# A change to a kernel

A Trainium2 kernel in raw Bass. Each change is traced through the code before it is run; then its result is given, and at the end why.

## The inputs

From the reference program:

~~~python
D_MODEL = 1024
BATCH = 1
SEQ = 256
DEPTH = 1
BRANCH_WIDTH = D_MODEL // 2
N_BRANCH = 3
ATT_HEADS = 4
ATT_HEAD_DIM = BRANCH_WIDTH // (2 * ATT_HEADS)
ATT_V_DIM = 2 * ATT_HEAD_DIM
ROPE_THETA = 10000.0
Q_BLOCK = 128
HY_WIDTH = BRANCH_WIDTH
HY_ORDER = 2
HY_SHORT = 3
HY_BANDS = 16
HY_EMB = 1 + 2 * HY_BANDS
HY_FILTER_HIDDEN = 64
HY_FAST_DECAY = 0.3
HY_SLOW_DECAY = 1.5
HY_TARGET = 1e-2
HY_SHIFT = 0.05
CF_WIDTH = BRANCH_WIDTH
CF_KERNEL = 31
Q_COLS = ATT_HEADS * 2 * ATT_HEAD_DIM
K_COLS = ATT_HEADS * 2 * ATT_HEAD_DIM
V_COLS = ATT_HEADS * ATT_V_DIM
HY_COLS = (HY_ORDER + 1) * HY_WIDTH
CF_COLS = 2 * CF_WIDTH
GATE_COLS = N_BRANCH * D_MODEL
IN_COLS = Q_COLS + K_COLS + V_COLS + HY_COLS + CF_COLS + GATE_COLS
N_EXPERTS = 32
TOP_K = 4
EXPERT_FF = D_MODEL
SWIGLU_LIMIT = 7.0
SWIGLU_ALPHA = 1.702
EPS = 1e-6
kernel_name = 'hybrid_parallel_diffattn_hyena_conformer_moe'
~~~

The reference program's inputs, by name, type and shape:

~~~text
x: float32 [1, 256, 1024]
c: float32 [1, 1024]
norm1_g: float32 [1, 1024]
norm2_g: float32 [1, 1024]
w_ada: float32 [1, 1024, 6144]
b_ada: float32 [1, 6144]
w_in: float32 [1, 1024, 7168]
b_in: float32 [1, 7168]
q_norm_g: float32 [1, 64]
k_norm_g: float32 [1, 64]
lam_q1: float32 [1, 64]
lam_k1: float32 [1, 64]
lam_q2: float32 [1, 64]
lam_k2: float32 [1, 64]
subln_g: float32 [1, 128]
hy_conv_w: float32 [1, 3, 1536]
hy_conv_b: float32 [1, 1536]
hf_w1: float32 [1, 33, 64]
hf_b1: float32 [1, 64]
hf_w2: float32 [1, 64, 64]
hf_b2: float32 [1, 64]
hf_w3: float32 [1, 64, 64]
hf_b3: float32 [1, 64]
hf_freq: float32 [1, 64]
hf_w4: float32 [1, 64, 2048]
hy_bias: float32 [1, 2, 512]
cf_dw_w: float32 [1, 31, 512]
cf_dw_b: float32 [1, 512]
cf_ln_g: float32 [1, 512]
cf_ln_b: float32 [1, 512]
w_branch: float32 [1, 3, 512, 1024]
w_out: float32 [1, 1024, 1024]
w_router: float32 [1, 1024, 32]
b_router: float32 [1, 32]
w_gu: float32 [1, 32, 1024, 2048]
b_gu: float32 [1, 32, 2048]
w_down: float32 [1, 32, 1024, 1024]
b_down: float32 [1, 32, 1024]
~~~

## The kernel

This version passes the check below. Parts that the changes do not touch are left out, as marked.

~~~python
import math
from contextlib import ExitStack
import numpy as np
import concourse.bass as bass
from concourse import mybir
P = 128
D = 1024
SEQ = 256
TT = SEQ // P
KT = D // P
W = 512
WT = W // P
# ... lines 13 to 32 left out
FAR = 4096.0
F32 = mybir.dt.float32
I32 = mybir.dt.int32
U32 = mybir.dt.uint32
ALU = mybir.AluOpType
ACT = mybir.ActivationFunctionType
AX_X = mybir.AxisListType.X
V_ADA, V_N1, V_BIN, V_SUB, V_DWB, V_LNG, V_LNB, V_C, V_HYB = 0, 16, 24, 68, 69, 73, 77, 81, 89
NET_Z = 2 * W
NET_W = NET_Z + SEQ
NET_B = NET_W + 3 * HF_HID
NET_COLS = NET_B + 4
PI_A, PI_B, PI_C = 6.28125, 0.0019350051879882812, 3.0199159819e-07
# ... lines 46 to 56 stand in the diff
    jobs += [(f"hyT{g}{t}", "act") for g in range(3) for t in range(TT)]
    jobs += [(f"u0{m}", "dve") for m in (0, 2, 1, 3)] + [("q0", "dve"), ("q1", "dve"), ("mean", "dve")]
    jobs += [("inv00", "dve"), ("inv01", "dve"), ("var", "dve"), ("k0", "dve"), ("k1", "dve")]
    jobs += [(f"u1{m}", "dve") for m in (0, 2, 1, 3)] + [("v0", "dve"), ("v1", "dve")]
    jobs += [("inv10", "dve"), ("inv11", "dve"), ("gate0", "act"), ("zT0", "act"), ("zT1", "act")]
    jobs += [(f"qkT{j}{t}", "act") for j in range(2) for t in range(TT)] + [("gate1", "act")]
    for h in range(HEADS + 2):
        if h < HEADS:
            jobs += [(f"score{h}{c}", "act") for c in range(2)]
        if h:
            jobs += [(f"gate{h + 1}", "act")]
        if h > 1:
            jobs += [(f"o{h - 2}", "dve")]
        if 0 < h <= HEADS:
            jobs += [(f"aT{h - 1}", "act")]
    jobs += [("gate7", "act"), ("gate8", "act"), ("oT0", "act"), ("oT1", "act")]
    jobs += [(f"gate{i}", "act") for i in range(9, 12)]
    jobs += [(f"merge{n}{m}", "dve") for n in range(3) for m in range(4)]
    jobs += [(f"adab{i}", "act") for i in range(8)]
    jobs += [(f"out{t}{c}", "dve") for t in range(TT) for c in range(2)]
    jobs += [(f"h2T{t}{c}", "act") for t in range(TT) for c in range(2)]
    jobs += [("partial", "act"), ("logits", "dve"), ("rank", "dve")]
    return jobs
JOBS = front_jobs()
# ... lines 81 to 87 stand in the diff
ORDINAL = {}
# ... lines 89 to 95 stand in the diff
_gates = [("in", c, f"gate{2 * i + 1}") for i, c in enumerate(GATE_CHUNKS)]
_ada = [("ada", 4 + i, i + 1) for i in range(8)]
_branch = [("branch", n, f"merge{n}3") for n in range(3)]
CHUNKS += _gates[0:2] + _ada[0:2] + _gates[2:3] + _ada[2:3] + _gates[3:4] + _ada[3:4] + _gates[4:5]
CHUNKS += _ada[4:6] + _gates[5:6] + _branch[0:1] + _ada[6:7] + _branch[1:2] + _ada[7:8] + _branch[2:3]
CHUNKS += [("wout", i, "out11") for i in range(2)]
CHUNK_NO = {(kind, i): n for n, (kind, i, _) in enumerate(CHUNKS)}
NF = len(CHUNKS)
MISC = [("gather_a0", "act"), ("gather_a1", "act"), ("turn_a", "act"), ("hidT_a0", "act"), ("hidT_a1", "act")]
MISC += [("gather_b0", "act"), ("add_a0", "dve"), ("gather_b1", "act")]
MISC += [(f"add_a{i}", "dve") for i in (1, 2, 3)]
MISC += [("turn_b", "act"), ("hidT_b0", "act"), ("hidT_b1", "act")]
# ... lines 108 to 124 left out
    def wait(self, n=None):
        self.eng.wait_ge(self.sem, self.n if n is None else n)
class LoopSteps:
    def __init__(self, eng, sem, before):
        self.eng, self.sem, self.before, self.n = eng, sem, before, 0
# ... lines 130 to 132 left out
    def wait(self):
        self.eng.wait_ge(self.sem, self.before + self.n)
BODY_STEPS = 4
def build_layer(nc, a, out):
    ctx = ExitStack()
    with ctx:
        def sb(name, shape, dt=F32):
            return ctx.enter_context(nc.sbuf_tensor(f"{name}_sb", shape, dt))
        def sem(name):
            return ctx.enter_context(nc.semaphore(name))
        bank = [ctx.enter_context(nc.psum_tensor(f"bank{i}", [P, 512], F32)) for i in range(8)]
# ... lines 144 to 152 left out
        area_2 = sb("area_2", [P, 5120])
# ... lines 154 to 163 left out
        before = sb("before", [P, P])
        flag = sb("flag", [P, 1], I32)
        def view(area, start, shape):
            n = math.prod(shape)
            v = area[:, start:start + n]
            if len(shape) == 1:
                return v
            names = "abcd"[:len(shape)]
            return v.rearrange(f"p ({' '.join(names)}) -> p {' '.join(names)}",
                               **dict(zip(names[1:], shape[1:])))
        hT = view(area_h, 0, [KT, SEQ])
        merged = hT
        w4 = view(area_1, 0, [2, W])
        w4s = view(area_4, 0, [2, W])
        x_n = view(area_2, 2560, [TT, D])
        hy_in = view(area_1, 0, [HY_T, SEQ + 2])
        hy_cv = view(area_6, 0, [HY_T, SEQ])
        dft_f = view(area_7, 0, [TT, 768])
        dft_i = view(area_7, 1536, [4, SEQ])
        gates = [view(area_7, 0, [KT, SEQ]), view(area_1, 0, [KT, SEQ]), view(area_1, 2048, [KT, SEQ])]
        w_router = view(area_7, 2048, [KT, EXPERTS])
# ... lines 185 to 190 stand in the diff
        hy = view(area_3, 0, [3, TT, W])
        hy_tmp = view(area_3, 3072, [2, W])
        qkT = view(area_3, 0, [2, HEADS, SEQ])
        prob = view(area_3, 2048, [2, 2, TT, SEQ])
        part = view(area_1, 2048, [4, 512])
        ysp = view(area_4, 0, [4, W])
        br_hy = view(area_4, 0, [WT, SEQ])
        br_at = view(area_4, 1024, [WT, SEQ])
        x = view(area_5, 0, [TT, D])
        cf_in = view(area_5, 0, [WT, SEQ + TAPS - 1])
        cf_cv = view(area_5, WT * (SEQ + TAPS - 1), [4, SEQ])
        cf_sq = view(area_5, 0, [WT, SEQ])
        ln_ms, ln_rt, ln_r, ln_t = (area_5[:, i * SEQ:(i + 1) * SEQ] for i in range(4))
        attT = view(area_5, 0, [2, TT, SEQ])
        att = view(area_5, 1024, [TT, W])
        window = view(area_6, 512, [TT, W])
        qkv = view(area_6, 0, [3, TT, W])
        xT = view(area_2, 0, [KT, 2 * SLOTS])
        gate_s = view(area_2, 1024, [FF])
# ... lines 210 to 212 left out
        h2 = view(area_3, 0, [TT, D])
        h2T = hT
        hidT = view(area_2, 2048, [KT, P])
        y_s = view(area_2, 3072, [D])
# ... lines 217 to 224 left out
        norm2_gain = view(area_3, 2048, [D])
        squares = view(area_2, 0, [W])
        chosen = view(area_2, 1024, [TT, TOPK, EXPERTS])
        chosen_w = view(area_2, 1280, [TT, TOPK, EXPERTS])
        cond, cond_sig = small[:, 0:8], small[:, 8:16]
# ... lines 230 to 248 left out
        chosen_n = view(area_2, 2048, [EXPERTS])
        part_logit = view(area_2, 1664, [SEQ])
        mask = view(area_2, 1536, [TT, EXPERTS])
        logit = view(area_2, 1600, [TT, EXPERTS])
        tile_sums = view(area_5, TT * D, [EXPERTS + 4])
# ... lines 254 to 256 left out
        cond_rep = view(area_h, 1472, [KT, 32])
# ... lines 258 to 263 left out
        hy_bias = view(area_8, 0, [2, W])
        br_cf = view(area_8, 0, [WT, SEQ])
        products_ready = sem("products_ready")
# ... lines 267 to 269 left out
        ada_summed = sem("ada_summed")
# ... lines 271 to 275 left out
        window_landed = sem("window_landed")
# ... lines 277 to 291 left out
        cond_ready = sem("cond_ready")
        xn_ready = sem("xn_ready")
# ... lines 294 to 339 left out
        def slot_of(kind, i):
            return ring[:, CHUNK_NO[kind, i] % WEIGHT_SLOTS, :]
        def wait_chunk(eng, kind, i):
            n = CHUNK_NO[kind, i]
            eng.wait_ge(slot_landed[n % WEIGHT_SLOTS], 16 * (n // WEIGHT_SLOTS + 1))
        def wait_emptied(eng, name):
            eng.wait_ge(emptied[EMPTIED_BY[name]], ORDINAL[name])
        def open_bank(pe, name):
            n = JOB[name]
            before_it = before_in_bank(BANK[n], n)
            if before_it is not None:
                wait_emptied(pe, before_it)
            return bank[BANK[n]]
        def product(eng, name):
# ... lines 354 to 368 stand in the diff
        def moe_chunk_landed(b, c):
            return moe_landed[SLOT_OF[PAIR_CHUNKS * b + c]]
        def wait_moe_chunk(eng, i, b, c):
            n = PAIR_CHUNKS * b + c
            eng.wait_ge(moe_chunk_landed(b, c), i * (16 * SLOT_OF.count(SLOT_OF[n]))
                        + 16 * SLOT_OF[:n + 1].count(SLOT_OF[n]))
        def moe_bank(name):
            return bank[6 + MISC_NO[name] % 2]
        def open_misc(pe, i, name):
            n = MISC_NO[name]
            prev = MISC[n - 2][0]
            by = MISC_BY[prev]
# ... lines 381 to 391 left out
        def _(sp):
            sp.dma_start(filter_net, a["filter_net"]).then_inc(mlp_landed, 16)
            sp.dma_start(vec[:, :, :], a["columns"].rearrange("p (i j) -> p i j", j=P)).then_inc(vec_landed, 16)
            def load_chunk(n):
                kind, i, _ = CHUNKS[n]
                if n >= WEIGHT_SLOTS:
                    wait_freed(n - WEIGHT_SLOTS)
                sp.dma_start(slot_view(kind, i), chunk_source(kind, i))\
                    .then_inc(slot_landed[n % WEIGHT_SLOTS], 16)
            def wait_freed(n):
                user = CHUNKS[n][2]
                if isinstance(user, str):
                    sp.wait_ge(products_ready, JOB[user] + 1)
# ... lines 405 to 413 stand in the diff
            load_chunk(4)
            sp.dma_start(dft_i, a["dft_i"].rearrange("(t p) m -> p t m", p=P)).then_inc(hyena_landed, 16)
            sp.dma_start(hy_bias, a["hy_bias"][0:1].to_broadcast([P, 2, W])).then_inc(hyena_landed, 16)
            for n in range(5, NF):
                load_chunk(n)
            def wait_used(i, b, c):
                if c < 7:
                    sp.wait_ge(weights_used, i * 20 + 10 * b + c + 1)
                elif c == 7:
                    sp.wait_ge(gate_up_done, i * 4 + 2 * b + 2)
                elif c < 11:
                    sp.wait_ge(weights_used, i * 20 + 10 * b + c)
                else:
                    sp.wait_ge(y_done, i * 4 + 2 * b + 2)
# ... lines 428 to 434 left out
            def load_moe(b, c, j):
# ... lines 436 to 443 left out
                sp.dma_start(dst, src).then_inc(moe_chunk_landed(b, c), 16)
# ... lines 445 to 453 left out
            def one_pass(p, first=False):
                i0 = p * BODIES
                for n in range(MOE_SLOTS):
                    if not first:
                        wait_slot(i0, n)
                    elif n < 4:
                        wait_freed(NF + n - WEIGHT_SLOTS)
                    elif n == 4:
                        sp.wait_ge(merge_done, 1)
                    elif n in (6, 7):
                        wait_freed(NF + n - 2 - WEIGHT_SLOTS)
                    elif n == 8:
                        sp.wait_ge(products_ready, JOB["partial"] + 1)
                    load_moe(n // PAIR_CHUNKS, n % PAIR_CHUNKS, 0)
                with sp.Fori(0, BODIES - 1) as j:
# ... lines 469 to 471 left out
            sp.wait_ge(flag_ready, 1)
            over = sp.value_load(flag[0:1, 0:1], min_val=0, max_val=SEQ)
            with sp.If(over > SLOTS):
                with sp.Fori(1, PASSES) as p:
                    one_pass(p)
            sp.wait_ge(out_ready, 1)
            for t in range(TT):
                sp.dma_start(out[0, t * P:(t + 1) * P, :], x[:, t, :]).then_inc(stored, 16)
            sp.wait_ge(stored, 16 * TT)
        @block.gpsimd
        def _(pool):
# ... lines 483 to 499 left out
            pool.wait_ge(products_ready, JOB["hyT21"] + 1)
            for t in range(TT):
                pool.dma_start(qkv[:, :, t, :], a["b_in"][0:1, 0:3 * W].rearrange("o (j m) -> o j m", m=W)
                               .to_broadcast([P, 3, W])).then_inc(attn_landed, 16)
# ... lines 504 to 506 left out
            pool.wait_ge(products_ready, JOB["inv11"] + 1)
# ... lines 508 to 513 left out
            pool.dma_start(area_2[0:1, D:5 * D], a["b_ada"][0:1, 2 * D:6 * D]).then_inc(mod_bias_landed, 16)
            pool.wait_ge(products_ready, JOB["oT1"] + 1)
            pool.dma_start(x[:, :, :], a["x"][0].rearrange("(t p) m -> p t m", p=P))\
                .then_inc(x_again_landed, 16)
            pool.dma_start(norm2_gain, a["norm2_g"].to_broadcast([P, D])).then_inc(gain2_landed, 16)
            for g in range(4):
                pool.dma_start(bias_gu[32 * g:32 * g + 32, :], a["b_experts"][:, g * 512:(g + 1) * 512])\
                    .then_inc(bias_landed, 16)
            for g in range(2):
                pool.dma_start(bias_down[32 * g:32 * g + 32, :], a["b_experts"][:, (4 + g) * 512:(5 + g) * 512])\
                    .then_inc(bias_landed, 16)
        @block.tensor
        def _(pe):
            def job(name):
                return open_bank(pe, name)
            def end(ins):
# ... lines 530 to 545 stand in the diff
                    col, s = parts[j]
                    b = job(f"spectrum{o}{j}")
                    for t in range(TT):
                        ins = pe.matmul(b[:, :], dft_f[:, t, col:col + P], filt[:, t, o, s, :],
                                        start=t == 0, stop=t == TT - 1)
                    end(ins)
            def mlp(n):
                b = job(f"mlp{n}")
                w, x_in = mlp_w[:, n, :], mlp_y[0:HF_HID, 3, :]
                if n == 0:
                    w, x_in = mlp_w[0:HF_EMB, 0, :], zT[:, :]
                else:
                    pe.wait_ge(sin_done, n)
                for half in range(2):
                    ins = pe.matmul(b[half * HF_HID:(half + 1) * HF_HID, 0:SEQ], w, x_in, start=True, stop=True)
                end(ins)
            mlp(0)
            mlp(1)
            ada(0)
            mlp(2)
            ada(1)
            pe.wait_ge(sin_done, 3)
            pe.wait_ge(w4_summed, 1)
            for s in range(2):
                for t in range(TT):
                    for o in range(2):
                        b = job(f"filter{o}{s}{t}")
# ... lines 573 to 585 stand in the diff
                    for t in range(TT):
                        c = (2 * i + kk) * P
                        ins = pe.transpose(b[:, (kk * TT + t) * P:(kk * TT + t + 1) * P],
# ... lines 589 to 595 stand in the diff
                for m in range(4):
                    c = 4 * i + m
# ... lines 598 to 607 stand in the diff
                wait_chunk(pe, kind, i)
                for m in range(2):
                    for k in range(KT):
                        ins = pe.matmul(b[:, m * SEQ:(m + 1) * SEQ], w[:, k, (m0 + m) * P:(m0 + m + 1) * P],
                                        hT[:, k, :], start=k == 0, stop=k == KT - 1)
                end(ins)
            def token_major(name, i, t):
                b = job(name)
                w = slot_view("in", i)
                wait_chunk(pe, "in", i)
                for k in range(KT):
                    ins = pe.matmul(b[:, :], hT[:, k, t * P:(t + 1) * P], w[:, k, :],
                                    start=k == 0, stop=k == KT - 1)
                end(ins)
            wait_emptied(pe, "xT2")
            wait_emptied(pe, "xT3")
# ... lines 624 to 630 left out
            spectrum(1, 0, 5)
            for g in range(3):
                pe.wait_ge(hy_conv_done, WT * (g + 1))
                for t in range(TT):
                    b = job(f"hyT{g}{t}")
# ... lines 636 to 638 left out
                    end(ins)
            def to_frequency(o):
                for m in (0, 2, 1, 3):
                    b = job(f"u{o}{m}")
# ... lines 643 to 645 left out
                    end(ins)
            def to_time(o):
                pe.wait_ge(spectra_mixed, 2 * o + 2)
                for t in range(TT):
                    b = job(f"inv{o}{t}")
# ... lines 651 to 653 left out
                    end(ins)
# ... lines 655 to 658 left out
            b = job("mean")
# ... lines 660 to 662 left out
            end(ins)
            pe.wait_ge(hyena_landed, 32)
            to_time(0)
            b = job("var")
# ... lines 667 to 669 left out
            end(ins)
# ... lines 671 to 681 left out
            for i in range(2):
                b = job(f"zT{i}")
# ... lines 684 to 688 left out
                end(ins)
            for j in range(2):
                for t in range(TT):
                    b = job(f"qkT{j}{t}")
# ... lines 693 to 695 left out
                    end(ins)
            gate(1)
            wait_emptied(pe, "qkT11")
            def scores(h):
                for c in range(2):
                    b = job(f"score{h}{c}")
# ... lines 702 to 705 left out
                    end(ins)
            def turn_weights(h):
                b = job(f"aT{h}")
# ... lines 709 to 713 left out
                end(ins)
            def attend(h):
                b = job(f"o{h}")
# ... lines 717 to 722 left out
                end(ins)
# ... lines 724 to 732 left out
            gate(7)
            gate(8)
            pe.wait_ge(o_ready, 1)
            for i in range(2):
                b = job(f"oT{i}")
                for m in range(2):
                    for t in range(TT):
                        c = (2 * i + m) * P
                        ins = pe.transpose(b[:, (m * TT + t) * P:(m * TT + t + 1) * P],
                                           att[:, t, c:c + P], ident[:, :])
                end(ins)
            for i in range(9, 12):
# ... lines 745 to 751 stand in the diff
                wait_chunk(pe, "branch", n)
                for mp in range(4):
                    b = job(f"merge{n}{mp}")
                    for m in range(2):
                        c = (2 * mp + m) * P
                        for k in range(WT):
                            ins = pe.matmul(b[:, m * SEQ:(m + 1) * SEQ], w[:, k, c:c + P],
                                            branch[:, k, :], start=k == 0, stop=k == WT - 1)
                    end(ins)
            wait_emptied(pe, "oT1")
            merge(0, br_at)
            wait_emptied(pe, "zT1")
# ... lines 764 to 771 left out
            for t in range(TT):
                for c in range(2):
                    b = job(f"out{t}{c}")
                    for k in range(KT):
                        w = slot_view("wout", k // WT)
                        ins = pe.matmul(b[:, :], merged[:, k, t * P:(t + 1) * P],
                                        w[:, k % WT, c * W:(c + 1) * W], start=k == 0, stop=k == KT - 1)
                    end(ins)
            def misc_end(ins):
                ins.then_inc(misc_done, 1)
            def gather(i, s, b, g):
                o = open_misc(pe, i, f"gather_{s}{g}")
                for kk in range(4):
                    c = (4 * g + kk) * P
                    for t in range(TT):
                        ins = pe.matmul(o[:, kk * P:(kk + 1) * P], h2[:, t, c:c + P],
# ... lines 788 to 792 left out
            def gate_bias(i, p, b):
                pe.wait_ge(bias_sel_made, 2 * i + p + b + 1)
                pe.wait_ge(gate_up_read, i * 4 + 4 + 2 * b)
                for n in range(4):
                    pe.matmul(bank[n][:, :], select_rows(b, n), bias_gu[32 * n:32 * n + 32, :],
                              start=True, stop=False, skip_group_check=True)
            def router():
                for n in range(4):
                    wait_emptied(pe, before_in_bank(n, len(JOBS)))
                pe.wait_ge(bias_landed, 16 * 6)
                gate_bias(0, 0, 0)
                for t in range(TT):
                    for c in range(2):
                        b = job(f"h2T{t}{c}")
                        pe.wait_ge(h2_ready, 2 * t + c + 1)
                        for k in range(4):
                            ins = pe.transpose(b[:, k * P:(k + 1) * P], h2[:, t, c * W + k * P:c * W + (k + 1) * P],
                                               ident[:, :])
                        end(ins)
                b = job("partial")
                pe.wait_ge(router_landed, 32)
                for t in range(TT):
                    for k in range(KT):
# ... lines 816 to 818 left out
                        ins = pe.matmul(b[32 * g:32 * g + 32, t * P:(t + 1) * P], w_router[:, k, :],
                                        h2T[:, k, t * P:(t + 1) * P], start=k < 4, stop=k >= 4,
                                        skip_group_check=True)
                end(ins)
                b = job("logits")
# ... lines 824 to 828 left out
                end(ins)
                b = job("rank")
                pe.wait_ge(mask_ready, 1)
                both = mask.rearrange("p t e -> p (t e)")
                pe.matmul(b[:, 0:2 * EXPERTS], before[:, :], both, start=True, stop=True, skip_group_check=True)
                pe.matmul(b[:, EXPERTS:2 * EXPERTS], ones[:, :], mask[:, 0, :], start=False, stop=True,
                          skip_group_check=True)
                end(pe.matmul(b[:, 64:64 + 2 * EXPERTS], ones[:, :], both, start=True, stop=True,
                              skip_group_check=True))
            def gate_up(i, b, p):
# ... lines 839 to 842 left out
                for k in range(KT):
# ... lines 844 to 853 left out
                    for n in (0, 2, 1, 3):
                        for e in range(2):
                            r = slice(e * SLOTS, (e + 1) * SLOTS)
                            ins = pe.matmul(bank[n][r, :], xT[:, k, r],
                                            w[:, e, n * 512:(n + 1) * 512],
                                            start=False, stop=k == KT - 1, skip_group_check=True)
                        if k == KT - 1 and n in (2, 3):
                            ins.then_inc(gate_up_done, 1)
                    if k < KT - 1:
# ... lines 863 to 878 left out
            def down_bias(i, b):
                pe.wait_ge(y_read, i * 4 + 4 + 2 * b)
                for n in range(2):
                    pe.matmul(bank[4 + n][:, :], select_rows(b, n), bias_down[32 * n:32 * n + 32, :],
                              start=True, stop=False, skip_group_check=True)
            def down(i, b, s):
                for ch in range(4):
# ... lines 886 to 891 left out
                    for n in range(2):
                        for kk in range(2):
                            k = 2 * ch + kk
                            for e in range(2):
                                r = slice(e * SLOTS, (e + 1) * SLOTS)
                                ins = pe.matmul(bank[4 + n][r, :], hidT[:, k, e * SLOTS:(e + 1) * SLOTS],
                                                w[:, e, kk, n * 512:(n + 1) * 512],
                                                start=False, stop=k == KT - 1, skip_group_check=True)
# ... lines 900 to 903 left out
            def scatter(i, s, b, n):
# ... lines 905 to 907 left out
                misc_end(pe.matmul(o[:, :], turned[:, t * P:(t + 1) * P], y_s[:, c * W:(c + 1) * W],
                                   start=True, stop=True))
            def body(i, p, last=False):
                for b, s in enumerate("ab"):
# ... lines 912 to 917 left out
                    elif not last:
# ... lines 919 to 935 left out
        def _(act):
            step = Steps(act, act_step)
            def out_of(name, ins):
                ins.then_inc(emptied["act"], 1)
            def copy_out(name, dst, cols=None):
                b = product(act, name)
                out_of(name, act.activation(dst, b[:, 0:cols] if cols else b[:, :], ACT.Copy))
            def root(n, dst, src):
                act.wait_ge(sqrt_asked, n)
                act.activation(dst, src, ACT.Sqrt).then_inc(sqrt_done, 1)
            act.wait_ge(vec_landed, 16)
            act.activation(cond_sig, vec[:, 0, V_C:V_C + KT], ACT.Sigmoid).then_inc(sig_ready, 1)
            def sine(n):
                act.wait_ge(sin_asked, n)
# ... lines 950 to 958 stand in the diff
                    .then_inc(x_squared, 1)
            root(1, x_rt, x_ms)
            act.wait_ge(r_ready, 1)
            act.wait_ge(x_squared, TT)
            for t in range(TT):
# ... lines 964 to 973 stand in the diff
                act.activation(hT[:, 2 * i, :], b[:, 0:SEQ], ACT.Identity,
                               bias=shift1[:, 2 * i:2 * i + 1], scale=n1_gain[:, 2 * i:2 * i + 1])
# ... lines 976 to 982 stand in the diff
                b = product(act, f"cg{i}")
                for m in range(2):
                    c = 2 * i + m
                    bias = V_BIN + HY_T + WT + c
                    ins = act.activation(cf_cv[:, c, :], b[:, m * SEQ:(m + 1) * SEQ], ACT.Sigmoid,
                                         bias=vec[:, 0, bias:bias + 1])
                out_of("", ins)
            for i in range(6):
                b = product(act, f"hy{i}")
                for m in range(2):
                    c = 2 * i + m
                    ins = act.activation(hy_in[:, c, 1:SEQ + 1], b[:, m * SEQ:(m + 1) * SEQ], ACT.Identity,
                                         bias=vec[:, 0, V_BIN + c:V_BIN + c + 1])
                out_of("", ins)
            for j in range(5):
                copy_out(f"spectrum1{j}", spectra[:, 1, j, :])
            for g in range(3):
                for t in range(TT):
                    copy_out(f"hyT{g}{t}", hy[:, g, t, :])
            def gate_out(i):
                b = product(act, f"gate{i}")
                for m in range(2):
                    c = 2 * i + m
                    bias = V_BIN + HY_T + 2 * WT + c
                    ins = act.activation(gates[c // KT][:, c % KT, :], b[:, m * SEQ:(m + 1) * SEQ],
# ... lines 1008 to 1013 left out
            for i in range(2):
                copy_out(f"zT{i}", br_hy[:, 2 * i:2 * i + 2, :].rearrange("p m s -> p (m s)"))
            for j in range(2):
                for t in range(TT):
                    b = product(act, f"qkT{j}{t}")
# ... lines 1019 to 1026 left out
            for h in range(HEADS + 2):
                if h < HEADS:
                    for c in range(2):
                        act.wait_ge(max_ready, 2 * h + c + 1)
                        b = product(act, f"score{h}{c}")
# ... lines 1032 to 1038 left out
                if 0 < h <= HEADS:
                    if h == 1:
                        act.wait_ge(br_cf_ready, 1)
                    if h > 2:
                        act.wait_ge(products_ready, JOB[f"o{h - 3}"] + 1)
                    b = product(act, f"aT{h - 1}")
# ... lines 1045 to 1049 left out
            for i in range(2):
                b = product(act, f"oT{i}")
# ... lines 1052 to 1061 left out
            for i in range(8):
                copy_out(f"adab{i}", mod_half(i))
            for t in range(TT):
                root(6 + t, g2_rt[:, t:t + 1], g2_ms[:, t:t + 1])
            for t in range(TT):
                for c in range(2):
                    b = product(act, f"h2T{t}{c}")
                    out_of("", act.activation(h2T[:, 4 * c:4 * c + 4, t * P:(t + 1) * P],
                                              b[:, :].rearrange("p (k s) -> p k s", k=4), ACT.Copy))
            copy_out("partial", part_logit, SEQ)
# ... lines 1072 to 1102 left out
        def _(dve):
            step = Steps(dve, dve_step)
            emptied_here = Steps(dve, emptied["dve"])
# ... lines 1106 to 1119 left out
            for n in range(3):
                b = product(dve, f"mlp{n}")
                emptied_here(dve.tensor_scalar(y, b[:, 0:SEQ], hf_col[:, n:n + 1], hf_col[:, 3:4],
                                               ALU.add, ALU.mult))
                emptied_here.wait()
# ... lines 1125 to 1132 left out
                if n == 0:
                    dve.wait_ge(vec_landed, 16)
                    dve.wait_ge(sig_ready, 1)
                    step(dve.tensor_tensor(cond, vec[:, 0, V_C:V_C + KT], cond_sig, ALU.mult))
                    step.wait()
                    dve.tensor_copy(cond_rep[:, :, :], cond.rearrange("p (k o) -> p k o", o=1)
                                    .to_broadcast([P, KT, 32])).then_inc(cond_ready, 1)
                    step(dve.tensor_scalar(sub_gain, vec[:, 0, V_SUB:V_SUB + 1], 1.0 - LAM_INIT, None, ALU.mult))
                    step(dve.tensor_tensor(w4s[:, 0, :], w4[:, 0, :], w4[:, 1, :], ALU.add))
                    dve.tensor_tensor(w4s[:, 1, :], w4[:, 0, :], w4[:, 1, :], ALU.subtract).then_inc(w4_summed, 1)
            dve.wait_ge(window_landed, 16)
            for s in range(2):
                for t in range(TT):
                    for o in range(2):
                        b = product(dve, f"filter{o}{s}{t}")
                        emptied_here(dve.tensor_tensor(filt[:, t, o, s, :], b[:, :], window[:, t, :], ALU.mult))
            dve.wait_ge(x_squared, TT)
            step(dve.tensor_scalar(x_ms, x_ss, 1.0 / D, EPS, ALU.mult, ALU.add))
            step.wait()
# ... lines 1152 to 1157 stand in the diff
            step(dve.memset(cf_in[:, :, SEQ + half_taps:], 0.0))
            b = product(dve, "modcol")
            step(dve.tensor_tensor(shift1, b[:, 0:KT], vec[:, 0, V_ADA:V_ADA + KT], ALU.add))
            emptied_here(dve.tensor_tensor(n1_gain, b[:, KT:2 * KT], vec[:, 0, V_ADA + KT:V_ADA + 2 * KT], ALU.add))
            emptied_here.wait()
            dve.scalar_tensor_tensor(n1_gain, n1_gain, 1.0, vec[:, 0, V_N1:V_N1 + KT], ALU.add, ALU.mult)\
                .then_inc(modcol_ready, 1)
            dve.memset(hy_in[:, :, 0:1], 0.0)
            dve.memset(hy_in[:, :, SEQ + 1:SEQ + 2], 0.0).then_inc(pads_zeroed, 1)
            dve.wait_ge(modcol_ready, 1)
            step.wait()
            for i in (1, 3):
                b = product(dve, f"xT{i}")
                for kk in range(2):
                    k = 2 * i + kk
                    ins = dve.tensor_scalar(hT[:, k, :], b[:, kk * SEQ:(kk + 1) * SEQ], n1_gain[:, k:k + 1],
                                            shift1[:, k:k + 1], ALU.mult, ALU.add)
                emptied_here(ins)
            wait_emptied(dve, "cg1")
            for i in range(2):
                b = product(dve, f"ca{i}")
# ... lines 1179 to 1184 left out
                emptied_here(ins)
            emptied_here.wait()
# ... lines 1187 to 1221 left out
            def mix(o):
                for half in range(2):
                    k_cos, k_sin, k_cos2 = ((0, 3, 2), (1, 4, 1))[half]
                    u_cos = product(dve, f"u{o}{half}")
                    if half == 0:
                        wait_emptied(dve, f"spectrum{o}4")
                    step(dve.tensor_tensor(ysp[:, half, :], u_cos[:, :], spectra[:, o, k_cos, :], ALU.mult))
                    u_sin = product(dve, f"u{o}{2 + half}")
                    step(dve.tensor_tensor(hy_tmp[:, 0, :], u_sin[:, :], spectra[:, o, k_sin, :], ALU.mult))
                    emptied_here(dve.tensor_tensor(ysp[:, 2 + half, :], u_cos[:, :], spectra[:, o, k_sin, :],
                                                   ALU.mult))
                    emptied_here(dve.tensor_tensor(hy_tmp[:, 1, :], u_sin[:, :], spectra[:, o, k_cos2, :],
# ... lines 1234 to 1236 left out
                    emptied_here.wait()
# ... lines 1238 to 1241 left out
            def hyena_step(o):
                for t in range(TT):
                    step(dve.tensor_tensor(hy_tmp[:, t, :], hy[:, 0, t, :], hy_bias[:, o, :], ALU.mult))
                for t in range(TT):
                    b = product(dve, f"inv{o}{t}")
                    step.wait()
                    emptied_here(dve.tensor_tensor(hy_tmp[:, t, :], b[:, :], hy_tmp[:, t, :], ALU.add))
                    emptied_here.wait()
# ... lines 1250 to 1252 left out
            def add_bias(j):
                for t in range(TT):
                    b = product(dve, f"{'qkv'[j]}{t}")
                    emptied_here(dve.tensor_tensor(qkv[:, j, t, :], b[:, :], qkv[:, j, t, :], ALU.add))
                emptied_here.wait()
# ... lines 1258 to 1296 left out
            def conformer_mean():
                b = product(dve, "mean")
                emptied_here(dve.scalar_tensor_tensor(
                    cf_cv, b[:, 0:SEQ].rearrange("p (o s) -> p o s", o=1).to_broadcast(all_tiles), -1.0 / W,
                    cf_cv, ALU.mult, ALU.add))
                emptied_here.wait()
                dve.tensor_tensor(cf_sq, cf_cv, cf_cv, ALU.mult).then_inc(centred, 1)
            def conformer_scale():
                b = product(dve, "var")
                emptied_here(dve.tensor_scalar(ln_ms, b[:, 0:SEQ], 1.0 / W, EPS, ALU.mult, ALU.add))
                emptied_here.wait()
# ... lines 1308 to 1344 left out
            def score_max(h):
                for c in range(2):
                    b = product(dve, f"score{h}{c}")
# ... lines 1348 to 1357 left out
                step.wait()
                for t in range(TT):
                    v = prob[:, h % 2, 1, t, :]
                    step(dve.tensor_scalar(v, v, s_inv[:, h, 1, t:t + 1], None, ALU.mult))
                step.wait()
                for t in range(TT):
                    v = prob[:, h % 2, 0, t, :]
                    ins = dve.scalar_tensor_tensor(v, v, s_inv[:, h, 0, t:t + 1], prob[:, h % 2, 1, t, :],
                                                   ALU.mult, ALU.add)
                ins.then_inc(att_ready, 1)
            score_max(0)
            score_max(1)
# ... lines 1370 to 1384 stand in the diff
                                             b[:, 0:2 * P].rearrange("p (t e) -> p t e", t=TT)))
            for h in range(HEADS):
                combine(h)
                if h + 2 < HEADS:
                    score_max(h + 2)
                if h:
                    o_out(h - 1)
                    ada_sum(h - 1)
            o_out(HEADS - 1)
            emptied_here.wait()
            tiny = 2.0 ** -64
            o_a, o_b = o_ms[:, 0:8], o_ms[:, 8:16]
# ... lines 1397 to 1435 left out
            for g, n in enumerate((0, 1, 2)):
                dve.wait_ge(gates_ready, g + 1)
                for m in range(4):
                    b = product(dve, f"merge{n}{m}")
                    gate_v = gates[n][:, 2 * m:2 * m + 2, :].rearrange("p k s -> p (k s)")
                    sum_v = merged[:, 2 * m:2 * m + 2, :].rearrange("p k s -> p (k s)")
                    if g == 0:
                        emptied_here(dve.tensor_tensor(sum_v, b[:, :], gate_v, ALU.mult))
                        continue
                    emptied_here(dve.tensor_tensor(hy_tmp[:, m % 2, :], b[:, :], gate_v, ALU.mult))
                    emptied_here.wait()
# ... lines 1447 to 1468 left out
            for t in range(TT):
                one = slice(t, t + 1)
                for c in range(2):
                    b = product(dve, f"out{t}{c}")
                    r = slice(c * W, (c + 1) * W)
                    emptied_here(dve.tensor_tensor(hy_tmp[:, c, :], b[:, :], g1[:, r], ALU.mult))
                    emptied_here.wait()
# ... lines 1476 to 1484 left out
                step(dve.tensor_scalar(g2_ms[:, one], g2_ss[:, one], 1.0 / D, EPS, ALU.mult, ALU.add))
# ... lines 1486 to 1489 left out
                for c in range(2):
                    r = slice(c * W, (c + 1) * W)
                    dve.scalar_tensor_tensor(h2[:, t, r], h2[:, t, r], g2_r[:, one], sh2[:, r],
                                             ALU.mult, ALU.add).then_inc(h2_ready, 1)
            b = product(dve, "logits")
            dve.wait_ge(router_landed, 32)
            emptied_here(dve.tensor_tensor(
                logit[:, :, :], b[:, 0:TT * EXPERTS].rearrange("p (t e) -> p t e", t=TT),
                b_router[:, :].rearrange("p (o e) -> p o e", o=1).to_broadcast([P, TT, EXPERTS]), ALU.add))
            emptied_here.wait()
# ... lines 1500 to 1527 left out
            b = product(dve, "rank")
# ... lines 1529 to 1547 left out
            def gate_up_half(i, b, half):
# ... lines 1549 to 1551 left out
                dve.tensor_scalar(gate_s[:, r], bank[half][:, :], LIMIT, None, ALU.min).then_inc(gate_min, 1)
                dve.tensor_scalar(up_s[:, r], bank[2 + half][:, :], LIMIT, -LIMIT, ALU.min, ALU.max)\
# ... lines 1554 to 1563 left out
            def add(i, s, n):
# ... lines 1565 to 1568 left out
                quarter = x[:, n % 2, (n // 2) * W:(n // 2 + 1) * W]
                dve.tensor_tensor(quarter, quarter, b[:, :], ALU.add).then_inc(misc_out["dve"], 1)
            def y_out(i, b):
                for n in range(2):
                    dve.wait_ge(y_done, i * 4 + 2 * b + n + 1)
                    r = slice(n * W, (n + 1) * W)
                    dve.tensor_tensor(y_s[:, r], bank[4 + n][:, :], g2[:, r], ALU.mult).then_inc(y_read, 1)
# ... lines 1576 to 1594 left out
            def one_pass(p, first=False):
# ... lines 1596 to 1603 left out
                if first:
                    b = product(dve, "rank")
# ... lines 1606 to 1608 left out
                    emptied_here(dve.tensor_reduce(most, chosen_n, AX_X, ALU.max))
                    emptied_here.wait()
# ... lines 1611 to 1623 left out
def shape_constants():
# ... lines 1625 to 1639 left out
    deltas = np.abs(np.linspace(math.log(1e-2) / 0.3, math.log(1e-2) / 1.5, W, dtype=f32))
    window = np.exp(-time * deltas[None, :]) + f32(0.05)
# ... lines 1642 to 1645 left out
    made = {"dft_f": dft_f, "dft_i": dft_i, "window": window, "rope": rope}
# ... lines 1647 to 1656 left out
def packed(inputs):
# ... lines 1658 to 1660 left out
    parts = [(0, V_ADA, b_ada[0, 0:2 * D]), (0, V_N1, v["norm1_g"]), (0, V_BIN, b_in[0, 3 * W:]),
# ... lines 1662 to 1668 left out
    for o in range(2):
        rows = slice(o * HF_HID, (o + 1) * HF_HID)
        net[rows, 0:2 * W] = v["hf_w4"][0, :, o * 2 * W:(o + 1) * 2 * W]
# ... lines 1672 to 1681 left out
def kernel(**inputs):
# ... lines 1683 to 1686 left out
    for name, v in {**inputs, **packed(inputs), **shape_constants()}.items():
# ... lines 1688 to 1691 left out
        args[name] = nc.dram_tensor(name, v.shape, mybir.dt.from_np(v.dtype), kind="ExternalInput").ap()
    out = nc.dram_tensor("layer_out", (1, SEQ, D), F32, kind="ExternalOutput").ap()
# ... lines 1694 to 1696 left out
~~~

## The check

Each version is built for the chip and then run in the instruction-level simulator with its race detector on. The run must end, and the outputs must be finite and agree with the reference within bounds. A version can fail by a data race, a semaphore race, a deadlock, NaN or inf, wrong values, a read of memory that it has not written, or a refusal by the build. The simulator fills memory that was never written with NaN and refuses most reads of bytes that still belong to an earlier tile.

## Change 1, to the kernel above

~~~diff
--- before.py
+++ after.py
@@ -46,11 +46,12 @@
 ROUND = 12582912.0
 HY_CHUNKS, CF_GATE, CF_VALUE, QKV_CHUNKS, GATE_CHUNKS = (3, 4, 5), 7, 6, (0, 1, 2), range(8, 14)
 def front_jobs():
-    jobs = [("mlp0", "dve"), ("mlp1", "dve"), ("ada0", "act"), ("mlp2", "dve"), ("ada1", "act")]
+    jobs = [("mlp0", "dve"), ("mlp1", "dve"), ("mlp2", "dve")]
     jobs += [(f"filter{o}{s}{t}", "dve") for s in range(2) for t in range(TT) for o in range(2)]
-    jobs += [("spectrum00", "act"), ("spectrum01", "act"), ("ada2", "act")]
-    jobs += [("spectrum02", "act"), ("ada3", "act"), ("spectrum03", "act"), ("xT0", "act"), ("modcol", "dve")]
-    jobs += [("xT1", "dve"), ("xT2", "act"), ("xT3", "dve"), ("spectrum04", "act")]
+    jobs += [("spectrum00", "act"), ("spectrum01", "act")]
+    jobs += [("ada0", "act"), ("ada1", "act"), ("ada2", "dve"), ("ada3", "dve")]
+    jobs += [("xT0", "act"), ("xT1", "dve"), ("xT2", "act"), ("xT3", "dve"), ("modcol", "dve")]
+    jobs += [("spectrum02", "act"), ("spectrum03", "act"), ("spectrum04", "act")]
     jobs += [("cg0", "act"), ("cg1", "act"), ("ca0", "dve"), ("ca1", "dve")]
     jobs += [(f"hy{i}", "act") for i in range(6)]
     jobs += [(f"spectrum1{j}", "act") for j in range(5)]
@@ -81,7 +82,8 @@
 JOB = {name: n for n, (name, _) in enumerate(JOBS)}
 EMPTIED_BY = dict(JOBS)
 ROUTER_BANKS = [4, 5, 6, 7, 6, 7, 4]
-BANK = [n % 8 for n in range(len(JOBS) - len(ROUTER_BANKS))] + ROUTER_BANKS
+START_BANKS = [0, 1, 2] + [3, 0, 1, 2, 3, 0, 1, 2] + [3, 0] + [4, 5, 6, 7] + [1, 2, 3, 0] + [5, 4, 6, 7]
+BANK = START_BANKS + [n % 8 for n in range(len(START_BANKS), len(JOBS) - len(ROUTER_BANKS))] + ROUTER_BANKS
 def before_in_bank(bank_no, n):
     earlier = [m for m in range(n) if BANK[m] == bank_no]
     return JOBS[earlier[-1]][0] if earlier else None
@@ -89,7 +91,7 @@
 for _e in ("act", "dve"):
     for _n, _name in enumerate(n for n, e in JOBS if e == _e):
         ORDINAL[_name] = _n + 1
-CHUNKS = [("ada", i, f"ada{i}") for i in range(4)]
+CHUNKS = [("ada", i, "ada3") for i in range(4)]
 CHUNKS += [("in", CF_GATE, "cg1"), ("in", CF_VALUE, "ca1")]
 CHUNKS += [("in", c, f"hy{2 * i + 1}") for i, c in enumerate(HY_CHUNKS)]
 CHUNKS += [("in", 0, "q1"), ("in", 1, "k1"), ("in", 2, "v1")]
@@ -185,6 +187,7 @@
         spectra = view(area_2, 0, [2, 5, W])
         mod_rows = view(area_2, D, [4, D])
         g1, sh2, sc2, g2 = (mod_rows[:, i, :] for i in range(4))
+        mod_all = view(area_2, D, [4 * D])
         def mod_half(i):
             return area_2[:, D + i * W:D + (i + 1) * W]
         filt = view(area_3, 0, [TT, 2, 2, W])
@@ -354,15 +357,21 @@
             eng.wait_ge(products_ready, JOB[name] + 1)
             return bank[BANK[JOB[name]]]
         def chunk_source(kind, i):
+            if kind == "ada" and i < 4:
+                return a["w_ada"][0, 2 * i * P:2 * (i + 1) * P, 0:2 * D].rearrange("(k p) m -> p k m", p=P)
             if kind == "ada":
-                return a["w_ada"][0, :, i * W:(i + 1) * W].rearrange("(k p) m -> p k m", p=P)
+                return a["w_ada"][0, (i - 4) * P:(i - 3) * P, 2 * D:6 * D].rearrange("p (k m) -> p k m", m=W)
             if kind == "in":
                 return a["w_in"][0, :, i * W:(i + 1) * W].rearrange("(k p) m -> p k m", p=P)
             if kind == "branch":
                 return a["w_branch"][0, i].rearrange("(k p) m -> p k m", p=P)
             return a["w_out"][0, i * W:(i + 1) * W, :].rearrange("(k p) m -> p k m", p=P)
         def slot_view(kind, i):
-            cols = W if kind in ("ada", "in") else D
+            cols = D
+            if kind == "in" or (kind == "ada" and i >= 4):
+                cols = W
+            elif kind == "ada":
+                cols = 2 * D
             return slot_of(kind, i).rearrange("p (k m) -> p k m", m=cols)
         def moe_slot(b, c):
             return moe_slots[SLOT_OF[PAIR_CHUNKS * b + c]]
@@ -405,9 +414,9 @@
                 else:
                     sp.wait_ge(ada_summed, user)
             load_chunk(0)
+            sp.dma_start(window, a["window"].rearrange("(t p) m -> p t m", p=P)).then_inc(window_landed, 16)
             load_chunk(1)
             sp.dma_start(x[:, :, :], a["x"][0].rearrange("(t p) m -> p t m", p=P)).then_inc(x_landed, 16)
-            sp.dma_start(window, a["window"].rearrange("(t p) m -> p t m", p=P)).then_inc(window_landed, 16)
             sp.dma_start(dft_f, a["dft_f"].rearrange("(t p) m -> p t m", p=P)).then_inc(dft_landed, 16)
             load_chunk(2)
             load_chunk(3)
@@ -530,16 +539,20 @@
                 ins.then_inc(products_ready, 1)
             pe.wait_ge(consts_made, 1)
             pe.wait_ge(mlp_landed, 16)
-            def ada(i):
-                b = job(f"ada{i}")
-                w = slot_view("ada", i)
-                pe.wait_ge(cond_ready, 1)
-                wait_chunk(pe, "ada", i)
-                for k in range(KT):
-                    g = k % 4
-                    ins = pe.matmul(b[32 * g:32 * g + 32, :], cond_rep[:, k, :], w[:, k, :],
-                                    start=k < 4, stop=k >= 4, skip_group_check=True)
-                end(ins)
+            def ada(c):
+                w = slot_view("ada", c)
+                if c == 0:
+                    pe.wait_ge(cond_ready, 1)
+                wait_chunk(pe, "ada", c)
+                for kk in range(2):
+                    k = 2 * c + kk
+                    for i in range(4):
+                        b = job(f"ada{i}") if k == 0 else bank[BANK[JOB[f"ada{i}"]]]
+                        g = (i + k) % 4
+                        ins = pe.matmul(b[32 * g:32 * g + 32, :], cond_rep[:, k, :], w[:, kk, i * W:(i + 1) * W],
+                                        start=k < 4, stop=k >= 4, skip_group_check=True)
+                        if k == KT - 1:
+                            end(ins)
             def spectrum(o, first, last):
                 parts = [(0, 0), (P, 0), (512, 0), (640, 1), (384, 1)]
                 for j in range(first, last):
@@ -573,13 +586,11 @@
                         r = slice(o * HF_HID, (o + 1) * HF_HID)
                         end(pe.matmul(b[:, :], mlp_y[r, 3, t * P:(t + 1) * P], w4s[r, s, :],
                                       start=True, stop=True))
+            ada(2)
             pe.wait_ge(dft_landed, 16)
             wait_emptied(pe, "filter011")
             spectrum(0, 0, 2)
-            ada(2)
-            spectrum(0, 2, 3)
             ada(3)
-            spectrum(0, 3, 4)
             def turn_x(i):
                 b = job(f"xT{i}")
                 for kk in range(2):
@@ -589,7 +600,8 @@
                                            x_n[:, t, c:c + P], ident[:, :])
                 end(ins)
             pe.wait_ge(xn_ready, TT)
-            turn_x(0)
+            for i in range(4):
+                turn_x(i)
             b = job("modcol")
             for i in range(4):
                 wait_emptied(pe, f"ada{i}")
@@ -598,10 +610,7 @@
                     ins = pe.matmul(b[:, c:c + 1], part[:, i, m * P:(m + 1) * P], mean_col[:, 0:1],
                                     start=True, stop=True)
             end(ins)
-            turn_x(1)
-            turn_x(2)
-            turn_x(3)
-            spectrum(0, 4, 5)
+            spectrum(0, 2, 5)
             def channel_major(name, kind, i, m0):
                 b = job(name)
                 w = slot_view(kind, i)
@@ -745,7 +754,7 @@
                 gate(i)
             def ada_rows(i):
                 b = job(f"adab{i}")
-                pe.wait_ge(ada_summed, i + 1)
+                pe.wait_ge(ada_summed, 8)
                 end(pe.matmul(b[:, :], ones[:, :], mod_half(i), start=True, stop=True))
             def merge(n, branch):
                 w = slot_view("branch", n)
@@ -950,9 +959,7 @@
                 act.activation(mlp_y[:, 3, :], mlp_y[:, 0, :], ACT.Sin).then_inc(sin_done, 1)
             sine(1)
             sine(2)
-            copy_out("ada0", part[:, 0, :])
             sine(3)
-            copy_out("ada1", part[:, 1, :])
             act.wait_ge(x_landed, 16)
             for t in range(TT):
                 act.activation(x_n[:, t, :], x[:, t, :], ACT.Square, accum_out=x_ss[:, t:t + 1])\
@@ -964,10 +971,8 @@
                 act.activation(x_n[:, t, :], x[:, t, :], ACT.Copy, scale=x_r[:, t:t + 1]).then_inc(xn_ready, 1)
             copy_out("spectrum00", spectra[:, 0, 0, :])
             copy_out("spectrum01", spectra[:, 0, 1, :])
-            copy_out("ada2", part[:, 2, :])
-            copy_out("spectrum02", spectra[:, 0, 2, :])
-            copy_out("ada3", part[:, 3, :])
-            copy_out("spectrum03", spectra[:, 0, 3, :])
+            copy_out("ada0", part[:, 0, :])
+            copy_out("ada1", part[:, 1, :])
             act.wait_ge(modcol_ready, 1)
             for i in (0, 2):
                 b = product(act, f"xT{i}")
@@ -976,7 +981,8 @@
                 out_of("", act.activation(hT[:, 2 * i + 1, :], b[:, SEQ:2 * SEQ], ACT.Identity,
                                           bias=shift1[:, 2 * i + 1:2 * i + 2],
                                           scale=n1_gain[:, 2 * i + 1:2 * i + 2]))
-            copy_out("spectrum04", spectra[:, 0, 4, :])
+            for j in range(2, 5):
+                copy_out(f"spectrum0{j}", spectra[:, 0, j, :])
             act.wait_ge(products_ready, JOB["modcol"] + 1)
             act.wait_ge(pads_zeroed, 1)
             for i in range(2):
@@ -1152,6 +1158,9 @@
             dve.sem_inc(sqrt_asked, 1)
             inverse_root(1, x_ms, x_rt, x_r, x_t)
             dve.sem_inc(r_ready, 1)
+            for i in (2, 3):
+                b = product(dve, f"ada{i}")
+                emptied_here(dve.tensor_copy(part[:, i, :], b[:, :]))
             half_taps = TAPS // 2
             dve.wait_ge(xn_ready, TT)
             step(dve.memset(cf_in[:, :, 0:half_taps], 0.0))
@@ -1370,15 +1379,12 @@
             def ada_sum(i):
                 if i == 0:
                     dve.wait_ge(mod_bias_landed, 16)
+                else:
+                    dve.wait_ge(ada_summed, i)
                 wait_chunk(dve, "ada", 4 + i)
-                w = slot_view("ada", 4 + i)
-                acc = mod_half(i)
-                for k in range(KT):
-                    ins = dve.scalar_tensor_tensor(acc, w[:, k, :], cond[:, k:k + 1], acc, ALU.mult, ALU.add)
-                    if k < KT - 1:
-                        step(ins)
-                        step.wait()
-                ins.then_inc(ada_summed, 1)
+                w = slot_of("ada", 4 + i)
+                dve.scalar_tensor_tensor(mod_all, w, cond[:, i:i + 1], mod_all, ALU.mult, ALU.add)\
+                    .then_inc(ada_summed, 1)
             def o_out(h):
                 b = product(dve, f"o{h}")
                 emptied_here(dve.tensor_copy(att[:, :, h * P:(h + 1) * P],
~~~

### Trace

1. The diff by hunk.
 - `front_jobs`: ada0-3 come after spectrum01, with ada2/ada3 moved to "dve". xT0-3 come next, then modcol, then spectrum02-04.
 - `START_BANKS`/`BANK`: explicit banks for the first jobs.
 - `CHUNKS`: the first four ada chunks are all freed by "ada3".
 - `mod_all`: area_2 columns 1024 to 5119.
 - `chunk_source`/`slot_view`: ada 0-3 are row blocks [2,2048]; ada 4+ are [8,512].
 - sp: the window load moves before chunk 1.
 - pe `ada(c)`: k-split over four banks.
 - pe order: ada(2), spectra 0-1, ada(3), turn_x 0-3, modcol, spectra 2-4.
 - `ada_rows` waits for `ada_summed` 8.
 - act: copies are reordered.
 - dve: copies ada2/ada3 into `part`.
 - `ada_sum`: one instruction per chunk.

2. Job numbers and banks.
 - mlp0-2 are 0-2, on banks 0,1,2.
 - Filters are 3-10, on 3,0,1,2,3,0,1,2.
 - spectrum00/01 are 11/12, on 3,0.
 - ada0-3 are 13-16, on 4-7.
 - xT0-3 are 17-20, on 1,2,3,0.
 - modcol is 21, on bank 5.
 - spectrum02-04 are 22-24, on 4,6,7.
 - The list has 3+8+2+4+4+4 = 25 entries, matching 25 jobs. cg0 is job 25 on bank 1.

3. Does `products_ready` rise in job order on pe? `ada` ends only at `k == KT - 1`, inside ada(3), with i = 0,1,2,3. That gives increments 14-17, after spectrum00/01 (12, 13) and before xT0 (18). turn_x gives 18-21, modcol 22, spectra 23-25. The numbering agrees.

4. Is the accumulation in `ada` sound? Bank 4 (i=0) sees g = k%4. k=0..3 starts each quadrant once and k=4..7 adds to it. Bank 5 sees g = 1,2,3,0 and again 1,2,3,0, also once each with start. By the Trainium skill's PSUM page, `first_mm` clears bits per bank and 32-partition quadrant, so no start clears another quadrant's sum. Intervening mlp2 and filter jobs use banks 0-3 only. Closed.

5. Operand layout. Chunk c holds rows 256c to 256c+255; `w[:, kk, ...]` with k = 2c+kk matches `cond_rep[:, k, :]`. In `ada_sum(i)`, rows 128i to 128i+127 over columns 2048-6143 are 4096 values per partition, equal to `mod_all`. The scalar `cond[:, i:i+1]` is k = i. For i>0 the wait on `ada_summed` i orders each accumulation behind the last. What partitions 1-127 of `mod_all` hold beforehand is in omitted lines, as it was for `mod_half`.

6. `part` occupies area_1 2048-4095, and hy_in covers 12*258 = 3096 columns of area_1. Could the pad memset hit `part` while pe reads it? The memsets follow `product(dve, "modcol")`, a wait for 22 that comes after the modcol matmuls. Those matmuls wait for all four ada copies. This overlap is ordered.

7. The act `emptied` ordinals. The job list gives spectrum00, spectrum01, ada0, ada1, xT0, xT2, spectrum02-04 = 1 to 9. The act code copies in exactly that order, with one `out_of` per job. These waits mean what their names say.

8. The dve ordinals.
 - From the list: mlp0-2 = 1-3, filters = 4-11, ada2 = 12, ada3 = 13, xT1 = 14, xT3 = 15, modcol = 16, ca0 = 17.
 - The dve program runs mlp (3), filters (11), ada2 (12), ada3 (13). It then runs `b = product(dve, "modcol")` with `emptied_here(dve.tensor_tensor(n1_gain, ...))`, giving 14. The loop `for i in (1, 3)` follows, giving xT1 = 15 and xT3 = 16.
 - That code was not moved, while the list put modcol after xT3. Three names therefore carry the wrong number: 14 really means modcol, 15 means xT1, 16 means xT3.

9. Who relies on those three numbers? Before reading hT, pe executes `wait_emptied(pe, "xT3")`, which is `emptied["dve"] >= 15`. That value is reached when xT1 has been emptied. The xT3 pass writes `hT[:, 6, :]` and `hT[:, 7, :]` afterwards. The projections that follow read `hT[:, k, :]` for k = 0..7, so k = 6 and 7 have no cover from this wait.

10. Could another wait cover them?
 - Before those reads pe runs spectrum02-04, opened on banks 4,6,7. They wait for ada0 (act 3), ada2 (dve 12) and ada3 (dve 13), all below 16.
 - cg0 on bank 1 waits for xT0 (act 5); cg1 on bank 2 for xT1 (dve 14); ca0 on bank 3 for xT2 (act 6); ca1 on bank 4 for spectrum02 (act 7).
 - The first job whose bank wait reaches 16 is hy0, job 29, bank 5, after modcol. The exact calls after the xT3 wait are in omitted lines, but cg0, cg1, ca0 and ca1 precede hy0 in JOBS.
 - Through act, xT0 and xT2 wait for `modcol_ready`, which dve raises before xT1 and xT3. `wait_chunk` follows sp's loads, whose printed freeing waits concern pe's products.
 - No printed edge runs from the xT3 write to pe's reads.

11. Could dve finish first by timing? After xT1, dve still has two operations over 256 columns, while pe may proceed as soon as spectrum04 is done. Real order may vary, but no semaphore enforces it, and a detector based on ordering needs no bad timing. The wait compares against one engine's in-order increments, so this is not a semaphore race.

12. Are the bank hand-overs harmed too? xT3's bank 0 is next used by hy3, job 32, which waits for 15; hy0 has already waited for 16 by then. cg1's wait for 14 is weak, but pe has already waited for 15, the real xT1. Both close. hy0's wait for 16 also covers the real modcol at 14.

13. Can the new order deadlock? turn_x needs filter, spectrum00 and spectrum01 copies; modcol needs ada0-3 copies. dve's modcol wait precedes xT1, but pe issues turn_x without needing xT emptied. act's `modcol_ready` wait comes after ada1. No cycle appears in the printed lines.

14. Weighing: the banks, accumulation and `mod_all` hold. The ordinals of xT1, xT3 and modcol disagree with dve's order, so pe's projection matmuls read hT tiles 6 and 7 unordered with dve's xT3 writes. Stale or NaN values are possible on some schedules, but the missing ordering exists on every schedule. The forecast is a data race on hT.

Verdict before the run: it fails with a data race (chance of passing: 4 in 100).

### Result

The version failed with a data race.

~~~text
RaceCondition: Single-core race (core 0)
READ(area_3h_sb) without proper synchronization with prior op WRITE(area_3h_sb) which is DVE instruction #52, but this READ is only synchronized with DVE instructions through #51.
Prior Instruction I-3973 : DVE TensorScalarPtr wait:S[products_ready]>=21 out=[dt.float32@area_3h_sb_set+5632:[[6144, 128], [1, 256]]] in=[dt.float32@bank0_set:[[512, 128], [1, 256]], dt.float32@small_sb_set+22:[[256, 128], [1, 1]], dt.float32@small_sb_set+30:[[256, 128], [1, 1]]] op0=AluOpType.mult reverse0=False op1=AluOpType.add reverse1=False apply_transpose=False is_tensor_scalar_addr=False is_scalar_tensor_tensor=False is_tensor_tensor_scan=False negate_second_output=False 
Current Instruction I-881 :  PE Matmult out=[dt.float32@bank1_set:[[512, 128], [1, 256]]] in=[dt.float32@area_3h_sb_set+5632:[[6144, 128], [1, 256]], dt.float32@ring_sb_set+19456:[[24576, 128], [1, 128]]] start_tensor_calc=False stop_tensor_calc=False tile_size=(128, 128) tile_position=(0, 0) 
~~~

## Trying a fix

Steps 8 and 9 found this fault. DVE #52 is the `xT3` write of `hT[:, 6, :]` from bank 0, waiting for 21. The PE read is in `cg0`, on bank 1. The wait for 15 covers only #51, the end of `xT1`.

~~~diff
--- before.py
+++ after.py
@@ -92,4 +92,5 @@
     for _n, _name in enumerate(n for n, e in JOBS if e == _e):
         ORDINAL[_name] = _n + 1
+ORDINAL["modcol"], ORDINAL["xT1"], ORDINAL["xT3"] = ORDINAL["xT1"], ORDINAL["xT3"], ORDINAL["modcol"]
 CHUNKS = [("ada", i, "ada3") for i in range(4)]
 CHUNKS += [("in", CF_GATE, "cg1"), ("in", CF_VALUE, "ca1")]
~~~

The three names get 14, 15 and 16, the order of dve's increments, so the wait for `xT3` now covers tiles 6 and 7. PE's own order and `JOB` stay as they are. The wait for 16 needs only products PE has already issued, so no cycle appears. The remaining risk is a later fault in `mod_all` or its left-out callers, hidden until now; the printed layout and waits there agree. Chance of passing: 85 in 100.

The patched version passed the check.

The run confirms that the renumbered ordinals remove the reported race; the patched version was not run on a chip. It cures the fault: the PE wait now rises to 16, behind the real `xT3` writes, and no part of the change is given up. What remains is an exception kept by hand beside `front_jobs`. Listing `modcol` before `xT1`, with PE's calls moved to match, should also mend it, but puts three of the four transposes behind `modcol`; it was not run.

## Why change 1 failed

The rule comes from the code: `wait_emptied(eng, name)` means what its name says only while `ORDINAL[name]` equals that engine's increments in program order. Before change 1, modcol stood ahead of xT1 and xT3, so list and program agreed. The Trainium skill's architecture overview calls unsynchronised access to shared memory by independent engines a real hazard, so a chip could read stale hT.

The trace in hindsight. Steps 8 and 9 decided it, and both hold. The message does not print the wait value 15; that comes from the recount.

One side remark in step 10 is false: "sp's loads, whose printed freeing waits concern pe's products". The printed code also has `sp.wait_ge(ada_summed, user)`. The conclusion stands, because the failing chunk is chunk 4: the ring offset 19456 = 4*4096 + 3072 puts it in slot 4, at first use.

Step 11's "pe may proceed as soon as spectrum04 is done" is too loose: the printed `wait_emptied(pe, "xT2")`, the bank wait of `cg0` and its `wait_chunk` must pass too. None of them waits for dve's `xT3` writes, so its conclusion also stands.

The other counts recompute correctly. Step 10's missing edge rested partly on left-out lines after the xT3 wait, and the message settles that. Step 5 left partitions 1-127 of `mod_all` to unseen lines; the patched version's pass closes that in the simulator only.

To carry over. When a job table supplies semaphore counts by name, and a change reorders the table, recount each engine's increments in program order and compare them with the table's ordinal for every name that a wait uses, whether it guards data or a bank. A number that is too low can leave an access unordered, unless another wait covers it, as in step 12.
